# A change to a kernel

A Trainium2 kernel in raw Bass. Each change is traced through the code before it is run; then its result is given, and at the end why.

## The inputs

From the reference program:

~~~python
D_MODEL = 1024
BATCH = 1
SEQ = 1024
DEPTH = 1
ML_H = 4
ML_HD = D_MODEL // 8
ML_W = ML_H * ML_HD
ML_CONV = 4
ML_CHUNK = 64
ATT_H = 8
ATT_KV = 2
ATT_HD = 64
ATT_W = ATT_H * ATT_HD
WINDOW = 128
ATT_BLOCK = WINDOW
ROPE_THETA = 10000.0
MIX_W = ML_W + ATT_W
IN_COLS = 4 * ML_W + 2 * ML_H + ATT_W + 2 * ATT_KV * ATT_HD
D_FF = 2816
FFN_CONV = 3
N_MOD = 6
RMS_EPS = 1e-6
HEAD_DIM = 64
N_Q_HEADS = 8
N_KV_HEADS = 2
Q_PER_KV = N_Q_HEADS // N_KV_HEADS
ATTN_WIDTH = N_Q_HEADS * HEAD_DIM
KV_WIDTH = N_KV_HEADS * HEAD_DIM
ROPE_PAIRS = HEAD_DIM // 4
Q_BLOCK = 128
POOL_WINDOWS = (2, 4, 8, 16)
N_POOL_GROUPS = len(POOL_WINDOWS)
POOL_WIDTH = D_MODEL - ATTN_WIDTH
POOL_GROUP_DIM = POOL_WIDTH // N_POOL_GROUPS
MIX_WIDTH = ATTN_WIDTH + POOL_WIDTH
IN_WIDTH = ATTN_WIDTH + 2 * KV_WIDTH + POOL_WIDTH
D_FF_2 = ((8 * D_MODEL // 3 + 255) // 256) * 256
GRID_W = 64
EPS = 1e-6
_drawn_inputs = setup_inputs
def setup_inputs(seed=0):
    out = dict(first_inputs(seed))
    for name, value in second_inputs(seed + 1).items():
        if name != "x":
            out[name + "_2"] = value
    return out
def setup_inputs(seed=0):
    import zlib
    import numpy as np
    out = dict(_drawn_inputs(seed))
    spreads = {}
    factors = {'pre_mix_g': 3.751,
     'ml_conv_b': 8.0,
     'ml_i_b': 200.0,
     'ml_norm_g': 7.46,
     'attn_sinks': 8.0,
     'attn_norm_g': 4.042,
     'post_mix_g': 3.787,
     'pre_ffn_g': 2.773,
     'ffn_conv_b': 6.994,
     'post_ffn_g': 3.962,
     'norm1_g_2': 2.774,
     'q_norm_g_2': 8.0,
     'k_norm_g_2': 8.0,
     'pool_b_2': 6.442,
     'pool_scale_2': 3.127,
     'norm2_g_2': 7.709}
    for name, (base, spread) in spreads.items():
        noise = np.random.default_rng([zlib.crc32(name.encode()), seed]).standard_normal(out[name].shape)
        drawn = base * np.exp(spread * noise) if base else spread * noise
        out[name] = __import__('jax').numpy.asarray(drawn.astype(out[name].dtype))
    for name, factor in factors.items():
        out[name] = (out[name] * factor).astype(out[name].dtype)
    return out
~~~

## The kernel

This version passes the check below. Parts that the changes do not touch are left out, as marked.

~~~python
import math
from contextlib import ExitStack
import concourse.bass as bass
from concourse import mybir
F32 = mybir.dt.float32
F32R = mybir.dt.float32r
ALU = mybir.AluOpType
ACT = mybir.ActivationFunctionType
AX = mybir.AxisListType
P = 128
D = 1024
T = 1024
DK = D // P
NB = T // P
HALF = 512
# ... lines 16 to 19 left out
GATE_COL = 4 * ML_W
# ... lines 21 to 23 left out
RING = 4
RAW = 2
AHEAD = 2
# ... lines 27 to 48 left out
    def __init__(self, off, i=None, per=0):
        self.off, self.i, self.per = off, i, per
# ... lines 51 to 54 left out
    def half(self, mul=1, add=0):
        return At(self.off // 2, self.i, self.per // 2).val(mul, add)
# ... lines 57 to 67 left out
    def __init__(self, eng, sem, start):
        self.eng, self.sem, self.n, self.box = eng, sem, start[0], start
    def step(self, ins):
        ins.then_inc(self.sem, 1)
        self.n += 1
        self.box[0] = self.n
    def wait(self, back=0):
        if self.n - back > 0:
            self.eng.wait_ge(self.sem, self.n - back)
    def link(self, ins):
        self.step(ins)
        self.wait()
def block_kernel(nc, a, out):
    ctx = ExitStack()
    with ctx:
# ... lines 83 to 85 left out
        def sem(name):
            if name not in sems:
                sems[name] = cleared.pop() if cleared else ctx.enter_context(nc.semaphore(name))
            return sems[name]
# ... lines 90 to 97 left out
        par = sb("par", [P, 384])
        mod = sb("mod", [P, 48])
        coef = sb("coef", [P, 48])
        identF = sb("identF", [P, P])
        onesF = sb("onesF", [P, P])
# ... lines 103 to 105 left out
        small = sb("small", [P, 64])
        identR = sb("identR", [P, P], F32R)
# ... lines 108 to 113 left out
        with nc.sbuf_tensor("row_hi", [P, RING * D], F32) as row_hi:
            pass
        whi = sb("whi", [P, RING, D], F32R)
        with nc.sbuf_tensor("row_lo", [P, RING * D], F32) as row_lo:
            pass
        wlo = sb("wlo", [P, RING, D], F32R)
        with nc.sbuf_tensor("chunk_work", [P, DK * T], F32) as chunk_work:
            pass
        hhi = sb("hhi", [P, DK, T], F32R)
        with nc.sbuf_tensor("lead_work", [P, DK * T], F32) as lead_work:
            pass
        hlo = sb("hlo", [P, DK, T], F32R)
        cbuf = sb("cbuf", [P, 4, T])
# ... lines 127 to 144 left out
        ps = [ctx.enter_context(nc.psum_tensor(f"ps{i}", [P, T], F32)) for i in range(4)]
        up, down = ps[0:2], ps[2:4]
        quad = [up[0], up[1], down[0], down[1]]
        x_park = nc.dram_tensor("x_park", (P, DK, T), F32, kind="Internal").ap()
# ... lines 149 to 151 left out
        hi_done, lo_done = sem("weights_hi"), sem("weights_lo")
        used = sem("tiles_multiplied")
        up_free = sem("up_free")
        s_dve, s_pool = sem("dve_step"), sem("pool_step")
        dve_n, pool_n = [0], [0]
# ... lines 157 to 190 left out
        def split_lo(dve, w):
            dve.wait_ge(hi_done, w.val(add=1 + RAW))
            hi, lo, src = whi[:, w.off % RING, :], wlo[:, w.off % RING, :], raw[:, w.off % RAW, :]
            if head_kind(w):
                for b in range(2):
                    hi_b, lo_b, src_b = head_parts(hi, lo, src, head_kind(w), b)
                    ins = nc.vector.tensor_tensor(lo_b, src_b, hi_b.bitcast(F32), ALU.subtract)
# ... lines 198 to 225 left out
        def tile_source(w):
            o = w.off
            if o < T_OUT:
                r = o - T_IN
                shift = 20 if r < 2 else 14 if r < 6 else -6 if r < 14 else -2 if r < 18 else -10
# ... lines 231 to 241 left out
        def product(pe, acc, w):
            s = w.off % RING
            pe.wait_ge(lo_done, w.val(add=1 + RAW))
            for hf in range(2):
                tok = slice(hf * HALF, (hf + 1) * HALF)
                for k in range(DK):
                    ws = slice(k * P, (k + 1) * P)
# ... lines 249 to 253 left out
        def half(h):
            return slice(h * HALF, (h + 1) * HALF)
        def product_by_tiles(pe, acc, w, between, passed=None):
            s = w.off % RING
            pe.wait_ge(lo_done, w.val(add=1 + RAW))
            for k in range(DK):
                if k in between:
                    between[k]()
                ws = slice(k * P, (k + 1) * P)
# ... lines 263 to 271 left out
        def product_half(acc, w, h, ks=range(DK)):
            s, tok = w % RING, half(h)
            for k in ks:
                ws = slice(k * P, (k + 1) * P)
# ... lines 276 to 279 left out
        def par_col(name, j=0, n=1):
            return par[:, PAR[name] + j:PAR[name] + j + n]
        def sum_squares(acc, sq, first, last):
            for hf in range(2):
                tok = slice(hf * HALF, (hf + 1) * HALF)
                mm = nc.tensor.matmul(acc[:, tok], onesF[:, :], sq[:, tok], start=first, stop=last)
            return mm
        def reduce_ada(bank, at, acc):
            for j in range(DK):
# ... lines 289 to 320 stand in the diff
        qg_scaled = coef[:, 36:37]
        gbias, eps, sinks_in, csig = small[:, 18:19], small[:, 19:20], small[:, 24:32], small[:, 32:40]
        s_par, s_small, s_c = sem("params_loaded"), sem("small_loaded"), sem("c_loaded")
        s_x = [sem(f"x_loaded{i}") for i in range(2)]
        s_ada = [sem(f"ada_loaded{i}") for i in range(len(ada_slots))]
# ... lines 326 to 336 stand in the diff
            if k == 0:
                return nc.vector.tensor_scalar(acc, row, csil[:, 0:1], None, ALU.mult)
            return nc.vector.scalar_tensor_tensor(out=acc, in0=row, scalar=csil[:, k:k + 1], in1=acc,
                                                  op0=ALU.mult, op1=ALU.add)
        def modulate(seg, sums):
            return nc.vector.tensor_tensor(mod[:, seg * DK:(seg + 1) * DK], sums, par[:, seg * DK:(seg + 1) * DK], ALU.add)
        def gains(c, gain, seg):
            return nc.vector.scalar_tensor_tensor(out=coef[:, 8 * c:8 * c + 8], in0=mod[:, 8 * seg:8 * seg + 8],
                                                  scalar=1.0 if seg in (1, 4) else 0.0, in1=par_col(gain, 0, 8),
                                                  op0=ALU.add, op1=ALU.mult)
# ... lines 347 to 437 stand in the diff
                ch = Chain(pool, s_pool, pool_n)
                for m in (par_in, identF, onesF, pairF, pairQ, causal, selF, band):
                    ch.step(nc.gpsimd.memset(m[tuple([slice(None)] * len(m.shape))], 1.0 if m is onesF else 0.0))
                ch.step(nc.gpsimd.memset(eps, EPS))
                ch.wait()
# ... lines 443 to 450 left out
                for b in range(4):
                    rows_ = pairQ[32 * b:32 * b + 32, :].rearrange("p (s h x) -> p s h x", s=2, h=2)
                    ch.link(nc.gpsimd.memset(rows_[:, :, b % 2, :], 1.0))
                for b in range(2):
                    select(band[:, b, :], [[-1, 2 * P]], P, 1, fill=NEG, op=ALU.is_ge)
# ... lines 456 to 523 stand in the diff
                srcs = {"ffn_conv_w01": a["ffn_conv_w"][0, 0:2, :].rearrange("t (j p) -> (t j) p", p=P),
                        "ffn_conv_w2": a["ffn_conv_w"][0, 2:3, :].rearrange("t (j p) -> (t j) p", p=P),
# ... lines 526 to 528 left out
                for name, k in PAR_ROWS:
                    if not name.startswith("pad"):
                        src = srcs[name] if name in srcs else a[name].rearrange("a (j p) -> (a j) p", p=P)
                        act.dma_start(par_in[r % P:r % P + k, r // P, :], src).then_inc(s_par, 16)
# ... lines 533 to 584 stand in the diff
                self.scaled_y, self.keep, self.back_parts = scaled_y, keep, back_parts
                self.shifted = sem(name + "_shifted") if keep is not None and shift is not None else None
                self.src, self.gain, self.shift, self.full = src, gain, shift, full
                self.y, self.y_gain, self.x_in, self.x_back = y, y_gain, x_in, x_back
                self.rounds = 2 if y is not None else 1
                self.squared = [sem(f"{name}_squares{r}") for r in range(self.rounds)]
                self.added = [sem(f"{name}_squares_added{r}") for r in range(self.rounds)]
                self.summed = [sem(f"{name}_sums{r}") for r in range(self.rounds)]
                self.rstd_done = [sem(f"{name}_rstd{r}") for r in range(self.rounds)]
                self.log_done, self.logs = sem(name + "_logs"), 0
                self.scaled, self.op_hi, self.op_lo = (sem(name + x) for x in ("_scaled", "_hi", "_lo"))
                self.parked = sem(name + "_x_parked")
                if self.rounds == 2:
                    self.y_scaled, self.x_sum = (sem(name + x) for x in ("_y_scaled", "_added"))
            def operand(self, k, tok):
                return cbuf[:, k % 2, tok] if self.keep is None else self.keep[:, k, tok]
            def sums(self, r, h):
                return up[r][:, half(h)]
            def slot(self, r, k):
# ... lines 604 to 606 left out
            def count(self, r, k, h, first):
                full = self.full if r == 0 else 0
                last = DK if first == 0 else self.n_total(r)
# ... lines 610 to 639 left out
            def pe_sums(self, pe, r, h):
                first = self.n_total(r)
# ... lines 642 to 674 left out
            def dve_operands(self, dve, h, ks):
                tok, n0 = half(h), h * DK
                for k in ks:
# ... lines 678 to 685 left out
                    if k >= 1:
                        j = k - 1
                        dve.wait_ge(self.op_hi, n0 + j + 1)
                        if self.shift is None or self.shifted:
                            ins = nc.vector.tensor_tensor(hlo[:, j, tok], self.operand(j, tok),
                                                          hhi[:, j, tok].bitcast(F32), ALU.subtract)
                        else:
                            ins = nc.vector.scalar_tensor_tensor(
# ... lines 694 to 797 left out
        def exponents(dve, c):
            dve.wait_ge(rows_in[c // 2], 16)
            nc.vector.tensor_tensor(row_bc[:, :, tok(c)], row_bc[:, :, tok(c)],
                                    causal[:, :].unsqueeze(1).to_broadcast([P, ML_H, P]), ALU.add).then_inc(masked, 1)
# ... lines 802 to 809 left out
        def stage_heads(sp):
# ... lines 811 to 814 left out
            for h in range(2):
                src = [a[n][0].rearrange("(a b j) -> b a j", a=2, b=2) for n in ("q_norm_g_2", "k_norm_g_2")]
                dst = (head_gains[0].rearrange("(b h a j) -> h b a j", b=2, h=2, a=2)[h],
                       head_gains[1].rearrange("(h b a j) -> h b a j", b=2, h=2, a=2)[h])
# ... lines 819 to 827 stand in the diff
                    if n == 0:
# ... lines 829 to 839 left out
                if t == N_IN - 1:
                    sp.wait_ge(rows_stored, 16)
                    sp.wait_ge(late_reduced, 6 - ADA_FIRST)
# ... lines 843 to 846 left out
                    sp.wait_ge(gains_stored, 16)
# ... lines 848 to 854 stand in the diff
                for k in range(DK):
# ... lines 856 to 859 left out
            for t in range(2, N_IN):
                pe.wait_ge(up_free, t + 1)
# ... lines 862 to 878 left out
        def in_act(act):
            def rotate(r):
                if r:
                    act.wait_ge(rope_step, 3 * r)
                for quarter in (0, 32, 64, 96):
                    src, dst = slice(quarter, quarter + 32), slice(quarter ^ 32, (quarter ^ 32) + 32)
                    nc.scalar.activation(turned_sin[dst, :], cbuf[src, ROPED[r] % 4, :], ACT.Copy,
                                         scale=-1.0 if quarter & 32 else 1.0).then_inc(rotated, 1)
            norm_mix.act(act)
            act.wait_ge(gate_loaded, 32)
            nc.scalar.activation(gate_w[:, :, 0, :], gateF[:, :, :], ACT.Copy).then_inc(gate_hi, 1)
            for t in range(2):
                split_hi(act, At(t + AHEAD))
            for t in range(N_IN):
                if t >= 2:
                    split_hi(act, At(t + AHEAD))
                if 4 <= t < 8:
                    n = t - 4
                    act.wait_ge(rope_step, 3 * n + 6)
# ... lines 898 to 903 stand in the diff
                        nc.scalar.preload_act_table_set(LN_EXP)
# ... lines 905 to 911 left out
                if kind == "qkv":
                    if t >= 4:
                        act.wait_ge(spilled[t % 4], 16)
                    nc.scalar.activation(c, acc, ACT.Copy).then_inc(up_free, 1)
                    act.wait_ge(up_free, t + 3)
                    act.sem_inc(raw_copied, 1)
                elif kind == "conv":
# ... lines 919 to 923 left out
                    nc.scalar.activation(c, acc, ACT.Identity, scale=conv_w(t - 6, 3),
                                         bias=par_col("ml_conv_b", t - 6)).then_inc(tap, 1)
# ... lines 926 to 955 left out
        def in_dve(dve):
            n = [0]
            def link(ins):
                ins.then_inc(g_dve, 1)
                n[0] += 1
                dve.wait_ge(g_dve, n[0])
# ... lines 962 to 1085 left out
        weights_, key_tok, scaled = ([work(ML_H, P) for _ in range(2)] for _ in range(3))
# ... lines 1087 to 1110 left out
        c_turned, c_tokens, c_weights, c_values, c_gain = (
            sem("chunk_" + x) for x in ("turned", "tokens", "weights", "values", "gains"))
# ... lines 1113 to 1411 left out
                def pe(self, pe):
                    for c in range(NB):
                        mm = nc.tensor.transpose(down[0][:, c * P:(c + 1) * P], va[:, c * P:(c + 1) * P], identF[:, :])
                    mm.then_inc(S["vturned"], 1)
# ... lines 1416 to 1750 left out
                            nc.vector.tensor_copy(sink_pos, sinks_in).then_inc(S["sinks"], 1)
# ... lines 1752 to 1788 left out
            def __init__(self, keys):
                self.keys = keys
            def sp(self, sp, first_query):
                in_sp(sp)
                chunk_sp(sp, first_query)
# ... lines 1794 to 1804 left out
            def pe(self, pe):
                in_pe(pe)
                self.last_turn = chunk_pe(pe, self.keys)
                pe.wait_ge(c_scaled, NB)
# ... lines 1809 to 1817 left out
            def __init__(self):
                self.squared, self.added, self.summed, self.log_done, self.rstd_done = (
                    sem("mix_" + x) for x in ("squares", "squares_added", "sums", "logs", "rstd"))
                self.product = sem("mix_products")
                self.op_hi, self.op_lo, self.lows = sem("mix_hi"), sem("mix_lo"), DK + 4
                self.u0 = n_up[0]
# ... lines 1824 to 1827 left out
            def sums(self, h):
                return down[1][:, half(1)] if h == 0 else down[0][:, half(0)]
# ... lines 1830 to 1896 left out
            def low(self, dve, j):
                dve.wait_ge(self.op_hi, j + 1)
                nc.vector.tensor_tensor(hlo[:, j, :], self.tile(j), hhi[:, j, :].bitcast(F32), ALU.subtract)\
                  .then_inc(self.op_lo, 1)
# ... lines 1901 to 1922 left out
            def __init__(self, name, base, lead, norm, back):
                self.base, self.lead, self.norm, self.back = base, lead, norm, back
                self.u0 = n_up[0]
                n_up[0] += DK
                self.first_half = sem(name + "_first_halves")
            def sp(self, sp):
                sp.wait_ge(self.lead.op_lo, self.lead.lows)
                sp.dma_start(xt, x_park).then_inc(self.back, 16)
                for t in range(4, DK + 4):
                    load(sp, At(self.base + t), tile_source(At(self.base + t)))
# ... lines 1933 to 2027 left out
        kept = ar(32, DK, T)
# ... lines 2029 to 2053 left out
                self.down_sums = nc.dram_tensor(name + "_sums", (self.Q, P, HALF), F32, kind="Internal").ap()
# ... lines 2055 to 2079 left out
            def step(self, n, e):
                return 7 * n + (e if n else self.FIRST.index(e)) + 1
# ... lines 2082 to 2409 left out
                nc.vector.tensor_tensor(self.wl(e), self.weight(j, e), self.wh(e).bitcast(F32), ALU.subtract).then_inc(F["wlo"], 1)
# ... lines 2411 to 2419 left out
                nc.vector.tensor_tensor(self.hid[p], acc, g, ALU.mult).then_inc(self.F["first"], 1)
# ... lines 2421 to 2863 left out
                nc.vector.tensor_tensor(self.hid[p], v, g, ALU.mult).then_inc(self.F["first"], 1)
# ... lines 2865 to 3034 left out
        x_back = hhi[:, :, :].bitcast(F32)
# ... lines 3036 to 3050 left out
            def __init__(self):
                self.loaded, self.given, self.step, self.mean = (
                    sem("pool_" + x) for x in ("in", "given", "steps", "means"))
                self.product_done, self.biased, self.steps = sem("pool_out"), sem("pool_bias"), 0
            def sp(self, sp):
                sp.dma_start(edge_t, a["edge"]).then_inc(self.loaded, 16)
                sp.dma_start(pool_wt, a["pool_w_2"][0].rearrange("g c d -> c g d")).then_inc(self.loaded, 16)
            def link(self, pool, ins):
                ins.then_inc(self.step, 1)
                self.steps += 1
                pool.wait_ge(self.step, self.steps)
# ... lines 3062 to 3123 left out
        tables, squared, summed, logs, roots, normed, turned, stepped, q_hi, q_lo, passed = (
            sem("rope2_" + x) for x in ("tables", "squares", "sums", "logs", "rstd", "normed", "rotated", "steps",
                                        "hi", "lo", "passed"))
# ... lines 3127 to 3131 left out
            def __init__(self, keys):
                self.keys = keys
# ... lines 3134 to 3190 left out
                def turn():
                    pe.wait_ge(normed, 5)
                    self.keys.pe(pe)
# ... lines 3194 to 3339 left out
            def __init__(self):
                self.op_hi, self.op_lo, self.lows = sem("mix2_hi"), sem("mix2_lo"), DK
                self.order = (6, 7, 0, 1, 5, 2, 3, 4)
# ... lines 3343 to 3350 left out
            def low(self, dve, j):
                dve.wait_ge(self.op_hi, self.order.index(j) + 1)
                nc.vector.tensor_tensor(hlo[:, j, :], self.tile(j), hhi[:, j, :].bitcast(F32), ALU.subtract)\
                  .then_inc(self.op_lo, 1)
# ... lines 3355 to 3489 left out
            def __init__(self):
                self.turned, self.copied, self.stored = sem("out_turned"), sem("out_copied"), sem("out_stored")
                self.left, self.right = sem("out_left_turned"), sem("out_right_turned")
                self.right_copied, self.act_left, self.dve_left = sem("out_right_copied"), sem("out_act_left"), sem("out_dve_left")
# ... lines 3494 to 3499 left out
            def turn(self, o, k, b):
                return nc.tensor.transpose(o, xt[:, k, b * P:(b + 1) * P], identF[:, :])
# ... lines 3502 to 3585 left out
    given = {**{n: _np.ascontiguousarray(inputs[n]) for n in _INS}, "rope": rope, "edge": edge}
# ... lines 3587 to 3593 left out
~~~

## The check

Each version is built for the chip and then run in the instruction-level simulator with its race detector on. The run must end, and the outputs must be finite and agree with the reference within bounds. A version can fail by a data race, a semaphore race, a deadlock, NaN or inf, wrong values, a read of memory that it has not written, or a refusal by the build. The simulator fills memory that was never written with NaN and refuses most reads of bytes that still belong to an earlier tile.

## Change 1, to the kernel above

~~~diff
--- before.py
+++ after.py
@@ -289,32 +289,15 @@
                 mm = nc.tensor.matmul(bank[:, at + j:at + j + 1], acc[:, j * P:(j + 1) * P], onesF[:, 0:1],
                                       start=True, stop=True)
             return mm
-        def pair_products(pe, w, op_lo, u0, after_two=None):
-            for t in range(2):
-                pe.wait_ge(up_free, u0 + t + 1)
-                pe.wait_ge(lo_done, w + t + 1 + RAW)
-            for k in range(DK):
-                if k == 2 and after_two:
-                    after_two(pe)
-                pe.wait_ge(op_lo, k + 1)
-                for t in range(2):
-                    s = (w + t) % RING
-                    ws = slice(k * P, (k + 1) * P)
-                    for hf in range(2):
-                        tok = slice(hf * HALF, (hf + 1) * HALF)
-                        o = up[t][:, tok]
-                        nc.tensor.matmul(o, whi[:, s, ws], hhi[:, k, tok], start=(k == 0), stop=False)
-                        nc.tensor.matmul(o, whi[:, s, ws], hlo[:, k, tok], start=False, stop=False)
-                        mm = nc.tensor.matmul(o, wlo[:, s, ws], hhi[:, k, tok], start=False, stop=(k == DK - 1))
-                    if k == DK - 1:
-                        mm.then_inc(used, 1)
         xt = ar(0, DK, T)
         xin = ar(32, NB, D)
-        ada_acc = [ar(64, D), chunk_work[:, 7 * D:8 * D]]
-        ada_slots = [cbuf[:, i, :] for i in range(2)] + [chunk_work[:, i * D:(i + 1) * D] for i in range(7)]
-        ada_slots += [v[:, i * D:(i + 1) * D] for v in (row_hi, row_lo) for i in (2, 3)]
+        ada_acc = ar(64, D)
+        ada_slots = [chunk_work[:, i * D:(i + 1) * D] for i in range(DK)] + [cbuf[:, i, :] for i in range(2)]
+        ada_slots += [v[:, i * D:(i + 1) * D] for v in (row_hi, row_lo) for i in (2, 3)] + [xin[:, i, :] for i in range(2)]
         c_in = lead_work[0:DK, 7 * T:7 * T + P]
-        c_turned = up[1][:, 0:DK]
+        mod_sums, params_out = [down[1][:, 0:DK], down[0][:, 0:DK]], down[1][:, HALF:HALF + 384]
+        zeros = small[:, 56:64]
+        c_turned = down[1][:, T - DK:T]
         par_in = ar(68, 3, P)
         band = gateF[:, :, :].rearrange("p a b -> p (a b)").rearrange("p (b k) -> p b k", b=2)
         csil, sinks, qg, kg = small[:, 0:8], small[:, 8:16], small[:, 16:17], small[:, 17:18]
@@ -326,11 +309,40 @@
         ada_added, ada_reduced = sem("ada_added"), sem("ada_reduced")
         par_turned, par_copied, c_done = sem("params_turned"), sem("params_copied"), sem("c_turned")
         x_turned, x_copied, x_squared, x_summed = sem("x_turned"), sem("x_copied"), sem("x_squared"), sem("x_summed")
-        squares, x_sums = lead_work[:, :].rearrange("p (k t) -> p k t", t=T), up[0][:, :]
+        x_unit = lead_work[:, :].rearrange("p (k t) -> p k t", t=T)
+        square_out, square_sums, token_rstd = x_unit[:, DK - 2, :], small[:, 40:48], small[:, 48:56]
+        rstd_blocks, rstd_all = cbuf[:, 2, :], cbuf[:, 3, :]
+        rstd_sums = up[0][:, :]
+        turned_to = [up[1], down[0], up[0], up[1], down[0], up[1], down[0], up[1]]
+        x_copied_late, x_scaled = sem("x_copied_late"), sem("x_scaled")
+        rstd_logs, rstd_tokens, rstd_spread, rstd_kept = (sem("rstd_" + x) for x in ("logs", "tokens", "spread", "kept"))
+        ada_multiplied, sums_zero, mod_ready = sem("ada_multiplied"), sem("sums_zeroed"), sem("mod_ready")
         gate_zero, gate_loaded, gate_hi = sem("gate_zeroed"), sem("gate_loaded"), sem("gate_hi")
         sinks_scaled, c_sig, consts = sem("sinks_scaled"), sem("c_sigmoid"), sem("constants_made")
         n_par = sum(not n.startswith("pad") for n, _ in PAR_ROWS)
         ADA_FIRST = 2
+        ADA_PE = 13
+        def half_rows(n):
+            h, k = n // DK, n % DK
+            return a["w_ada"][0][k * P:(k + 1) * P, 0:2 * D].rearrange("p (s c) -> p s c", s=2)[:, :, h * HALF:(h + 1) * HALF]
+        def multiply_ada(pe, n):
+            sums = mod_sums[n // DK]
+            if n % DK == 0:
+                nc.tensor.matmul(sums, onesF[:, :], zeros, start=True, stop=False)
+            pe.wait_ge(s_ada[n], 16)
+            for j in range(DK):
+                mm = nc.tensor.matmul(sums[:, j:j + 1], ada_slots[n][:, j * P:(j + 1) * P], csil[:, n % DK:n % DK + 1],
+                                      start=False, stop=(n == DK - 1 and j == DK - 1))
+            mm.then_inc(ada_multiplied, 1)
+        def modulate_half(h):
+            def part(v):
+                return v.rearrange("p (s h j) -> p h s j", s=2, h=2)[:, h, :, :]
+            return nc.vector.tensor_tensor(part(mod[:, 0:2 * DK]),
+                                           mod_sums[h].rearrange("p (s j) -> p s j", s=2),
+                                           part(par[:, 0:2 * DK]), ALU.add)
+        def gains_half(h):
+            return nc.vector.scalar_tensor_tensor(out=coef[:, 4 * h:4 * h + 4], in0=mod[:, DK + 4 * h:DK + 4 * h + 4],
+                                                  scalar=1.0, in1=par_col("pre_mix_g", 4 * h, 4), op0=ALU.add, op1=ALU.mult)
         def ada_rows(seg, k):
             return a["w_ada"][0][k * P:(k + 1) * P, seg * D:(seg + 1) * D]
         def add_ada_row(acc, row, k):
@@ -347,91 +359,95 @@
         LN_EXP = "natural_log_exp_and_others"
         def coef_col(c, k):
             return coef[:, 8 * c + k:8 * c + k + 1]
-        class Norm:
-            def __init__(self, name, src, gain, shift, y=None, y_gain=None, x_in=None, x_back=None, given=None, park=True):
-                self.name, self.src, self.gain, self.shift = name, src, gain, shift
-                self.y, self.y_gain, self.x_in, self.x_back = y, y_gain, x_in, x_back
-                self.given, self.park = given, park
-                self.sq_done, self.sum_done = sem(name + "_squares"), sem(name + "_sums")
-                self.x_sum, self.log_done, self.rstd_done = sem(name + "_added"), sem(name + "_logs"), sem(name + "_rstd")
-                self.parked, self.scaled = sem(name + "_x_parked"), sem(name + "_scaled")
-                self.op_hi, self.op_lo = sem(name + "_hi"), sem(name + "_lo")
-                self.rounds = 2 if y is not None else 1
-                self.sums = [given] if y is None else [given, up[0][:, :]]
-                self.rstd = [cbuf[:, 2, :], cbuf[:, 3, :]]
+        class FirstNorm:
+            def __init__(self):
+                self.parked, self.scaled = sem("norm_mix_x_parked"), sem("norm_mix_scaled")
+                self.op_hi, self.op_lo = sem("norm_mix_hi"), sem("norm_mix_lo")
             def sp(self, sp):
-                if self.park:
-                    if self.y is not None:
-                        sp.wait_ge(self.x_sum, DK)
-                    sp.dma_start(x_park, self.src).then_inc(self.parked, 16)
-            def act_rstd(self, act, r):
-                nc.scalar.activation(self.rstd[r], self.sums[r], ACT.Ln, bias=eps, scale=1.0 / D).then_inc(self.log_done, 1)
-                act.wait_ge(self.log_done, r + 1)
-                nc.scalar.activation(self.rstd[r], self.rstd[r], ACT.Exp, scale=-0.5).then_inc(self.rstd_done, 1)
+                sp.dma_start(x_park, xt).then_inc(self.parked, 16)
+            def value(self, k):
+                return x_unit[:, 4 + k, :] if k < 4 else cbuf[:, k % 2, :]
+            def pe(self, pe):
+                for n in range(DK, DK + 3):
+                    multiply_ada(pe, n)
+                for t in range(2):
+                    pe.wait_ge(up_free, t + 1)
+                    pe.wait_ge(lo_done, t + 1 + RAW)
+                for k in range(DK):
+                    if k == 4:
+                        pe.wait_ge(ada_added, DK * 2 - ADA_PE)
+                        for j in range(DK):
+                            mm = nc.tensor.matmul(mod_sums[1][:, j:j + 1], ada_acc[:, j * P:(j + 1) * P],
+                                                  onesF[:, 0:1], start=False, stop=(j == DK - 1))
+                        mm.then_inc(ada_reduced, 1)
+                    pe.wait_ge(self.op_lo, k + 1)
+                    for t in range(2):
+                        ws = slice(k * P, (k + 1) * P)
+                        for hf in range(2):
+                            tok = slice(hf * HALF, (hf + 1) * HALF)
+                            o = up[t][:, tok]
+                            nc.tensor.matmul(o, whi[:, t, ws], hhi[:, k, tok], start=(k == 0), stop=False)
+                            nc.tensor.matmul(o, whi[:, t, ws], hlo[:, k, tok], start=False, stop=False)
+                            mm = nc.tensor.matmul(o, wlo[:, t, ws], hhi[:, k, tok], start=False, stop=(k == DK - 1))
+                        if k == DK - 1:
+                            mm.then_inc(used, 1)
+                    if k < ADA_PE - DK - 3:
+                        multiply_ada(pe, DK + 3 + k)
             def act(self, act):
-                last = self.rounds - 1
-                if last == 1:
-                    self.act_rstd(act, 0)
-                    for k in range(DK):
-                        act.wait_ge(self.x_sum, k + 1)
-                        if k >= 2:
-                            act.wait_ge(self.sum_done, k - 1)
-                        nc.scalar.activation(cbuf[:, k % 2, :], self.src[:, k, :], ACT.Square)\
-                          .then_inc(self.sq_done, 1)
-                    act.wait_ge(self.sum_done, DK)
                 for k in range(DK):
-                    act.wait_ge(self.scaled, last * DK + k + 1)
-                    if self.shift is None:
-                        ins = nc.scalar.activation(hhi[:, k, :], cbuf[:, k % 2, :], ACT.Copy)
+                    if k < 4:
+                        ins = nc.scalar.activation(hhi[:, k, :], x_unit[:, k, :], ACT.Identity, scale=coef_col(0, k),
+                                                   bias=mod[:, k:k + 1])
                     else:
-                        ins = nc.scalar.activation(hhi[:, k, :], cbuf[:, k % 2, :], ACT.Identity, bias=self.shift(k))
+                        act.wait_ge(self.scaled, k + 1)
+                        ins = nc.scalar.activation(hhi[:, k, :], self.value(k), ACT.Identity, bias=mod[:, k:k + 1])
                     ins.then_inc(self.op_hi, 1)
-                if self.park:
-                    act.wait_ge(self.parked, 16)
-            def pe(self, pe):
-                if self.rounds == 2:
-                    for k in range(DK):
-                        pe.wait_ge(self.sq_done, k + 1)
-                        sum_squares(self.sums[1], cbuf[:, k % 2, :], k == 0, k == DK - 1).then_inc(self.sum_done, 1)
-            def pe_pair(self, pe, w, u0):
-                pair_products(pe, w, self.op_lo, u0)
             def dve(self, dve):
-                src, y, last = self.src, self.y, self.rounds - 1
-                if y is not None:
-                    dve.wait_ge(self.rstd_done, 1)
-                    for k in range(DK + 1):
-                        if k < DK:
-                            nc.vector.scalar_tensor_tensor(out=y[:, k, :], in0=y[:, k, :], scalar=self.y_gain(k),
-                                                           in1=self.rstd[0], op0=ALU.mult, op1=ALU.mult)\
-                              .then_inc(self.scaled, 1)
-                        if k == 1:
-                            dve.wait_ge(self.x_back, 16)
-                        if k >= 1:
-                            dve.wait_ge(self.scaled, k)
-                            nc.vector.tensor_tensor(src[:, k - 1, :], self.x_in[:, k - 1, :], y[:, k - 1, :],
-                                                    ALU.add).then_inc(self.x_sum, 1)
-                dve.wait_ge(self.rstd_done, last + 1)
-                for k in range(DK + 1):
+                def value(k):
+                    if k < 4:
+                        ins = nc.vector.tensor_scalar(self.value(k), x_unit[:, k, :], coef_col(0, k), mod[:, k:k + 1],
+                                                      ALU.mult, ALU.add)
+                    else:
+                        if k >= 6:
+                            dve.wait_ge(self.op_lo, k - 1)
+                        ins = nc.vector.scalar_tensor_tensor(out=self.value(k), in0=xt[:, k, :], scalar=coef_col(0, k),
+                                                             in1=rstd_all, op0=ALU.mult, op1=ALU.mult)
+                    ins.then_inc(self.scaled, 1)
+                def low(k):
+                    dve.wait_ge(self.scaled, k + 1)
+                    dve.wait_ge(self.op_hi, k + 1)
+                    if k < 4:
+                        ins = nc.vector.tensor_tensor(hlo[:, k, :], self.value(k), hhi[:, k, :].bitcast(F32), ALU.subtract)
+                    else:
+                        ins = nc.vector.scalar_tensor_tensor(out=hlo[:, k, :], in0=self.value(k), scalar=mod[:, k:k + 1],
+                                                             in1=hhi[:, k, :].bitcast(F32), op0=ALU.add, op1=ALU.subtract)
+                    ins.then_inc(self.op_lo, 1)
+                def add_row(n):
+                    first = n == ADA_PE
+                    dve.wait_ge(s_ada[n], 16)
+                    if first:
+                        ins = nc.vector.tensor_scalar(ada_acc, ada_slots[n], csil[:, n % DK:n % DK + 1], None, ALU.mult)
+                    else:
+                        dve.wait_ge(ada_added, n - ADA_PE)
+                        ins = nc.vector.scalar_tensor_tensor(out=ada_acc, in0=ada_slots[n], scalar=csil[:, n % DK:n % DK + 1],
+                                                             in1=ada_acc, op0=ALU.mult, op1=ALU.add)
+                    ins.then_inc(ada_added, 1)
+                for k in range(4):
+                    value(k)
+                    low(k)
+                    if k >= 1:
+                        add_row(ADA_PE + k - 1)
+                dve.wait_ge(ada_reduced, 1)
+                modulate_half(1).then_inc(mod_ready, 1)
+                dve.wait_ge(mod_ready, 1)
+                gains_half(1).then_inc(mod_ready, 1)
+                dve.wait_ge(mod_ready, 2)
+                for k in range(4, DK + 1):
                     if k < DK:
-                        if k >= 2:
-                            dve.wait_ge(self.op_lo, k - 1)
-                        nc.vector.scalar_tensor_tensor(out=cbuf[:, k % 2, :], in0=src[:, k, :], scalar=self.gain(k),
-                                                       in1=self.rstd[last], op0=ALU.mult, op1=ALU.mult)\
-                          .then_inc(self.scaled, 1)
-                    if k >= 1:
-                        j = k - 1
-                        dve.wait_ge(self.op_hi, j + 1)
-                        if self.shift is None:
-                            ins = nc.vector.tensor_tensor(hlo[:, j, :], cbuf[:, j % 2, :],
-                                                          hhi[:, j, :].bitcast(F32), ALU.subtract)
-                        else:
-                            ins = nc.vector.scalar_tensor_tensor(
-                                out=hlo[:, j, :], in0=cbuf[:, j % 2, :], scalar=self.shift(j),
-                                in1=hhi[:, j, :].bitcast(F32), op0=ALU.add, op1=ALU.subtract)
-                        ins.then_inc(self.op_lo, 1)
-                if self.park:
-                    dve.wait_ge(self.parked, 16)
-        norm_mix = Norm("norm_mix", xt, lambda k: coef_col(0, k), lambda k: mod[:, k:k + 1], given=x_sums)
+                        value(k)
+                    if k > 4:
+                        low(k - 1)
+        norm_mix = FirstNorm()
         with nc.Block("setup") as block:
             @block.gpsimd
             def _(pool):
@@ -456,68 +472,65 @@
                     select(band[:, b, :], [[1, 2 * P]], -1, -1, fill=NEG, op=ALU.is_ge)
                 ch.link(nc.gpsimd.memset(band[:, 0, 0:P], NEG))
                 nc.gpsimd.memset(small[:, 20:21], 0.0).then_inc(consts, 1)
+                pool.dma_start(sinks_in, a["attn_sinks"].partition_broadcast(P)[:, 0, :]).then_inc(s_small, 16)
+                pool.dma_start(small[0:4, 18:19], a["ml_i_b"].rearrange("a p -> p a")).then_inc(s_small, 16)
+                pool.dma_start(small[32:36, 18:19], a["ml_f_b"].rearrange("a p -> p a")).then_inc(s_small, 16)
             @block.sync
             def _(sp):
                 sp.dma_start(c_in, a["c"].rearrange("a (j p) -> (a j) p", p=P)).then_inc(s_c, 16)
                 xv = a["x"][0].rearrange("(b p) d -> p b d", p=P)
                 for b in range(2):
                     sp.dma_start(xin[:, 4 * b:4 * b + 4, :], xv[:, 4 * b:4 * b + 4, :]).then_inc(s_x[b], 16)
-                def ada_load(n):
-                    slot = n % len(ada_slots)
-                    sp.dma_start(ada_slots[slot], ada_rows(n // DK, n % DK)).then_inc(s_ada[slot], 16)
-                for n in range(ADA_FIRST * DK):
-                    if n >= len(ada_slots):
-                        sp.wait_ge(ada_added, n - len(ada_slots) + 1)
-                    ada_load(n)
-                for w in range(RAW):
-                    load(sp, At(w), tile_source(At(w)))
-                sp.dma_start(sinks_in, a["attn_sinks"].partition_broadcast(P)[:, 0, :]).then_inc(s_small, 16)
-                sp.dma_start(small[0:4, 18:19], a["ml_i_b"].rearrange("a p -> p a")).then_inc(s_small, 16)
-                sp.dma_start(small[32:36, 18:19], a["ml_f_b"].rearrange("a p -> p a")).then_inc(s_small, 16)
-                sp.wait_ge(gate_zero, 1)
-                for g in range(2):
-                    src = a["w_in"][0].rearrange("(k p) c -> p k c", p=P)[:, :, GATE_COL + 4 * g:GATE_COL + 4 * g + 4]
-                    sp.dma_start(gateF[:, :, 32 * g:32 * g + 4], src).then_inc(gate_loaded, 16)
-                for w in range(RAW, 4):
-                    load(sp, At(w), tile_source(At(w)))
+                for n in range(2 * DK):
+                    if n == 4:
+                        for w in range(RAW):
+                            load(sp, At(w), tile_source(At(w)))
+                    if n == 2 * DK - 2:
+                        sp.wait_ge(x_turned, DK)
+                        sp.wait_ge(x_squared, NB)
+                    sp.dma_start(ada_slots[n].rearrange("p (s c) -> p s c", s=2), half_rows(n)).then_inc(s_ada[n], 16)
             @block.tensor
             def _(pe):
                 pe.sem_inc(used, RING)
                 pe.wait_ge(s_pool, 10)
                 pe.wait_ge(s_c, 16)
                 nc.tensor.transpose(c_turned, c_in, identF[0:DK, 0:DK]).then_inc(c_done, 1)
-                def params():
-                    pe.wait_ge(s_par, 16 * n_par)
-                    for c in range(3):
-                        mm = nc.tensor.transpose(up[1][:, HALF + c * P:HALF + (c + 1) * P], par_in[:, c, :], identF[:, :])
-                    mm.then_inc(par_turned, 1)
-                def turn(k):
-                    if k >= 2:
-                        pe.wait_ge(x_copied, k - 1)
-                    for b in range(NB):
-                        if k == 0 and b % 4 == 0:
-                            pe.wait_ge(s_x[b // 4], 16)
-                        mm = nc.tensor.transpose(down[k % 2][:, b * P:(b + 1) * P], xin[:, b, k * P:(k + 1) * P],
-                                                 identF[:, :])
-                    mm.then_inc(x_turned, 1)
-                def sums(k):
-                    pe.wait_ge(x_squared, k + 1)
-                    mm = sum_squares(x_sums, squares[:, k, :], k == 0, k == DK - 1)
-                    if k == DK - 1:
-                        mm.then_inc(x_summed, 1)
-                turn(0)
-                turn(1)
-                params()
-                for k in range(DK):
-                    if k + 2 < DK:
-                        turn(k + 2)
-                    sums(k)
-                    if k == 4:
-                        pe.wait_ge(ada_added, DK)
-                        reduce_ada(up[1], 0, ada_acc[0]).then_inc(ada_reduced, 1)
-                pe.wait_ge(par_copied, 1)
-                pe.wait_ge(ada_added, 2 * DK)
-                reduce_ada(up[1], HALF, ada_acc[1]).then_inc(ada_reduced, 1)
+                def turn(k, blocks):
+                    for b in blocks:
+                        mm = nc.tensor.transpose(turned_to[k][:, b * P:(b + 1) * P], xin[:, b, k * P:(k + 1) * P], identF[:, :])
+                    if blocks[-1] == NB - 1:
+                        mm.then_inc(x_turned, 1)
+                for b in range(2):
+                    pe.wait_ge(s_x[b], 16)
+                    for k in range(3):
+                        turn(k, range(4 * b, 4 * b + 4))
+                pe.wait_ge(sums_zero, 1)
+                pe.wait_ge(c_sig, 2)
+                multiply_ada(pe, 0)
+                pe.wait_ge(x_copied, 1)
+                turn(3, range(NB))
+                multiply_ada(pe, 1)
+                pe.wait_ge(s_par, 16 * n_par)
+                for c in range(3):
+                    mm = nc.tensor.transpose(params_out[:, c * P:(c + 1) * P], par_in[:, c, :], identF[:, :])
+                mm.then_inc(par_turned, 1)
+                pe.wait_ge(x_copied, 2)
+                turn(4, range(NB))
+                multiply_ada(pe, 2)
+                pe.wait_ge(x_copied, 4)
+                pe.wait_ge(rstd_spread, 1)
+                for hf in range(2):
+                    mm = nc.tensor.matmul(rstd_sums[:, half(hf)], onesF[:, :], rstd_blocks[:, half(hf)], start=True, stop=True)
+                mm.then_inc(x_summed, 1)
+                turn(5, range(NB))
+                multiply_ada(pe, 3)
+                pe.wait_ge(x_copied_late, 1)
+                turn(6, range(NB))
+                multiply_ada(pe, 4)
+                pe.wait_ge(x_copied_late, 2)
+                turn(7, range(NB))
+                for n in range(5, DK):
+                    multiply_ada(pe, n)
             @block.scalar
             def _(act):
                 act.wait_ge(s_pool, 1)
@@ -533,52 +546,67 @@
                     r += k
                 act.sem_inc(hi_done, RAW)
                 act.sem_inc(up_free, 2)
+                nc.scalar.preload_act_table_set(LN_EXP)
                 act.wait_ge(c_done, 1)
-                nc.scalar.activation(csig, c_turned, ACT.Sigmoid).then_inc(c_sig, 1)
-                nc.scalar.preload_act_table_set(LN_EXP)
-                act.wait_ge(consts, 1)
-                act.wait_ge(s_pool, pool_n[0])
-                nc.scalar.activation(identR[:, :], identF[:, :], ACT.Copy).then_inc(consts, 1)
-                nc.scalar.activation(bandR[:, :, :], band, ACT.Copy).then_inc(consts, 1)
-                for k in range(DK):
+                nc.scalar.activation(csig, c_turned, ACT.Exp, scale=-1.0).then_inc(c_sig, 1)
+                for b in range(NB):
+                    act.wait_ge(s_x[b // 4], 16)
+                    if b:
+                        act.wait_ge(x_squared, b)
+                    nc.scalar.activation(square_out, xin[:, b, :], ACT.Square, accum_out=square_sums[:, b:b + 1])\
+                      .then_inc(x_squared, 1)
+                    if b == 3:
+                        act.wait_ge(consts, 1)
+                        act.wait_ge(s_pool, pool_n[0])
+                        nc.scalar.activation(identR[:, :], identF[:, :], ACT.Copy).then_inc(consts, 1)
+                        nc.scalar.activation(bandR[:, :, :], band, ACT.Copy).then_inc(consts, 1)
+                act.wait_ge(x_squared, NB)
+                nc.scalar.activation(token_rstd, square_sums, ACT.Ln, bias=eps, scale=1.0 / D).then_inc(rstd_logs, 1)
+                act.wait_ge(rstd_logs, 1)
+                nc.scalar.activation(token_rstd, token_rstd, ACT.Exp, scale=-0.5).then_inc(rstd_tokens, 1)
+                for k in range(4, DK):
                     act.wait_ge(x_turned, k + 1)
-                    nc.scalar.activation(xt[:, k, :], down[k % 2][:, :], ACT.Copy).then_inc(x_copied, 1)
-                    act.wait_ge(x_copied, k + 1)
-                    nc.scalar.activation(squares[:, k, :], xt[:, k, :], ACT.Square).then_inc(x_squared, 1)
-                for w in range(AHEAD):
-                    split_hi(act, At(w))
-                act.wait_ge(x_summed, 1)
-                norm_mix.act_rstd(act, 0)
+                    nc.scalar.activation(xt[:, k, :], turned_to[k][:, :], ACT.Copy).then_inc(x_copied_late, 1)
+                    if k == 4:
+                        act.wait_ge(x_summed, 1)
+                        nc.scalar.activation(rstd_all, rstd_sums, ACT.Copy).then_inc(rstd_kept, 1)
+                    elif k < 4 + 1 + AHEAD:
+                        split_hi(act, At(k - 5))
             @block.vector
             def _(dve):
                 dve.sem_inc(lo_done, RAW)
+                ch = Chain(dve, s_dve, dve_n)
+                nc.vector.memset(zeros, 0.0).then_inc(sums_zero, 1)
                 dve.wait_ge(c_sig, 1)
-                ch = Chain(dve, s_dve, dve_n)
-                ch.link(nc.vector.tensor_tensor(csil, csig, c_turned, ALU.mult))
+                ch.link(nc.vector.tensor_scalar(csig, csig, 1.0, 1e37, ALU.add, ALU.min))
+                ch.link(nc.vector.reciprocal(csig, csig))
+                nc.vector.tensor_tensor(csil, csig, c_turned, ALU.mult).then_inc(c_sig, 1)
+                dve.wait_ge(s_small, 16 * 3)
+                nc.vector.tensor_scalar(sinks, sinks_in, -1.0, None, ALU.mult).then_inc(sinks_scaled, 1)
+                for k in range(4):
+                    dve.wait_ge(x_turned, k + 1)
+                    nc.vector.tensor_copy(xt[:, k, :], turned_to[k][:, :]).then_inc(x_copied, 1)
+                dve.wait_ge(rstd_tokens, 1)
+                nc.vector.tensor_tensor(rstd_blocks.rearrange("p (b t) -> p b t", t=P),
+                                        identF[:, :].unsqueeze(1).to_broadcast([P, NB, P]),
+                                        token_rstd.unsqueeze(2).to_broadcast([P, NB, P]), ALU.mult).then_inc(rstd_spread, 1)
+                dve.wait_ge(par_turned, 1)
+                nc.vector.tensor_copy(par[:, :], params_out).then_inc(par_copied, 1)
+                dve.wait_ge(x_summed, 1)
+                for k in range(4):
+                    if k == 0:
+                        dve.wait_ge(x_copied, 4)
+                    nc.vector.tensor_tensor(x_unit[:, k, :], xt[:, k, :], rstd_sums, ALU.mult).then_inc(x_scaled, 1)
                 dve.wait_ge(consts, 3)
                 nc.vector.memset(gateF[:, :, :], 0.0).then_inc(gate_zero, 1)
-                for n in range(ADA_FIRST * DK):
-                    slot, k = n % len(ada_slots), n % DK
-                    dve.wait_ge(s_ada[slot], 16 * (n // len(ada_slots) + 1))
-                    if k:
-                        dve.wait_ge(ada_added, n)
-                    add_ada_row(ada_acc[n // DK], ada_slots[slot], k).then_inc(ada_added, 1)
-                    if n == 3:
-                        dve.wait_ge(par_turned, 1)
-                        nc.vector.tensor_copy(par[:, :], up[1][:, HALF:HALF + 384]).then_inc(par_copied, 1)
-                    if n == 12:
-                        dve.wait_ge(par_copied, 1)
-                        dve.wait_ge(ada_reduced, 1)
-                        ch.link(modulate(0, up[1][:, 0:DK]))
                 for w in range(AHEAD):
                     split_lo(dve, At(w))
-                dve.wait_ge(ada_reduced, 2)
-                ch.link(modulate(1, up[1][:, HALF:HALF + DK]))
-                ch.step(gains(0, "pre_mix_g", 1))
+                dve.wait_ge(par_copied, 1)
                 ch.step(nc.vector.tensor_tensor(coef[:, 32:36], par_col("pool_b_2", 0, 4), par_col("pool_scale_2", 0, 4),
                                                 ALU.mult))
-                dve.wait_ge(s_small, 16 * 3)
-                nc.vector.tensor_scalar(sinks, sinks_in, -1.0, None, ALU.mult).then_inc(sinks_scaled, 1)
+                dve.wait_ge(ada_multiplied, DK)
+                ch.link(modulate_half(0))
+                ch.step(gains_half(0))
         class HalfNorm:
             def __init__(self, name, src, gain, shift, full, y=None, y_gain=None, x_in=None, x_back=None,
                          scaled_y=None, keep=None, back_parts=1):
@@ -819,9 +847,15 @@
                 for d, s in zip(dst, src):
                     sp.dma_start(d, s).then_inc(heads_staged, 16)
         def in_sp(sp):
-            norm_mix.sp(sp)
+            for w in range(RAW, 4):
+                load(sp, At(w), tile_source(At(w)))
+            sp.wait_ge(gate_zero, 1)
+            for g in range(2):
+                src = a["w_in"][0].rearrange("(k p) c -> p k c", p=P)[:, :, GATE_COL + 4 * g:GATE_COL + 4 * g + 4]
+                sp.dma_start(gateF[:, :, 32 * g:32 * g + 4], src).then_inc(gate_loaded, 16)
             sp.dma_start(cos_1, a["rope"][:, 0, :]).then_inc(tables_in, 16)
             sp.dma_start(sin_1, a["rope"][:, 1, :]).then_inc(tables_in, 16)
+            norm_mix.sp(sp)
             for t in range(4, N_IN + 4):
                 load(sp, At(t), tile_source(At(t)))
                 for n in late_at(t - 2):
@@ -848,7 +882,7 @@
                     for c in range(1, 4):
                         gain_load(sp, c)
         def in_pe(pe):
-            norm_mix.pe_pair(pe, 0, 0)
+            norm_mix.pe(pe)
             pe.wait_ge(gate_hi, 2)
             for hf in range(2):
                 tok = slice(hf * HALF, (hf + 1) * HALF)
@@ -898,6 +932,8 @@
                     if n >= 2:
                         act.wait_ge(hi_stored[n % 2], 32)
                         act.wait_ge(query_lo, n - 1)
+                    if n == 0:
+                        act.wait_ge(norm_mix.parked, 16)
                     nc.scalar.activation(query_hi_of[n % 2], cbuf[:, (t - 2) % 4, :], ACT.Copy).then_inc(query_hi, 1)
                 if t in (EXP_FROM + 1, EXP_FROM + 2):
                     if t == EXP_FROM + 1:
~~~

### Trace

1. Hunks in order.
   - Hunk 1 drops `pair_products`. It makes `ada_acc` one buffer at `ar(64)` and gives 16 `ada_slots`: chunk_work 0-7, cbuf 0-1, row_hi and row_lo 2-3, xin 0-1. It also places `mod_sums`, `params_out` and `c_turned` in `down`.
   - Hunk 2 adds semaphores, `half_rows`, `multiply_ada`, `modulate_half` and `gains_half`.
   - Hunk 3 replaces `Norm` by `FirstNorm`.
   - Hunk 4 rewrites setup for pool, sp and pe.
   - Hunk 5 rewrites part of act, and dve.
   - Hunk 6 moves the weight and gate loads into `in_sp` and the park behind the table loads. Hunk 7 calls `norm_mix.pe`. Hunk 8 puts a `parked` wait in `in_act` at n = 0.

2. Do the half rows meet the right columns? `half_rows(n)` views 2D columns as s=2 and takes 512 at h. A slot then holds s=0 in j 0-3 and s=1 in j 4-7. `modulate_half(h)` views `mod_sums[h]` as (s j) with j=4 and `par[:, 0:16]` as (s h j). For h=1, s=1, j=0 the source column is D+512, which is mod index 12, and `mod[:, DK + 4]` is 12. The indices agree.

3. Accumulation bits. `multiply_ada` at n=0 starts with `start=True` over 8 columns of zeros, then uses `start=False`. The bank is the first half of down[1]. Could another start clear it? Parameter transposes go to down[1] 512-895 and c_turned to 1016-1023, both in the other bank. Turns use up[0], up[1] and down[0] only. For n=8 the bank is down[0] first half, in the next block, with no turn there. The final sums use `start=False` over written columns. Each sum is kept.

4. Who adds which row? PE takes 0-7 in setup, then 8, 9, 10, then `k < 2` gives 11 and 12. DVE takes 13, 14 and 15 at k=1, 2, 3. `pe.wait_ge(ada_added, DK * 2 - ADA_PE)` is 3. All sixteen are counted once.

5. Setup turns.
   - k=0,1,2 go to up[1], down[0], up[0].
   - turn(3) into up[1] waits x_copied 1, and turn(4) into down[0] waits 2.
   - `rstd_sums` in up[0] waits 4, past the k=2 copy.
   - turn(5) into up[1] follows 4, turn(6) into down[0] waits late 1, and turn(7) into up[1] waits late 2.
   
   Every reuse has its reader's increment.

6. Can setup stall? PE waits c_sig 2. DVE gives it after ACT's 1, which needs only c_done. DVE then needs three pool DMAs and turns 1-3. Turn 4 (k=3) needs x_copied 1. ACT reaches rstd_tokens from s_x and pool alone. DVE gives rstd_spread, then waits par_turned, which PE gave before its rstd_spread wait. SP stops at n=14 for x_turned 8; PE needs only rows 0-4 before turn(7). No cycle forms.

7. c_turned: ACT reads it, DVE reads it for csil and gives c_sig 2, and PE waits for that before writing the same bank with parameters. The clamp `1e37, ALU.add, ALU.min` keeps reciprocal's input at or below 1e37.

8. rstd. `square_sums[p,b]` is summed per token. `rstd_blocks` is identity times the token value, and ones times that gives r[t,b] on every partition at column b*128+t. Scale 1/D and exponent -0.5 give the right root. DVE's x_unit multiply has only one PSUM input.

9. Question: do two engines meet in up[0]? DVE runs `x_unit[:, k, :], xt[:, k, :], rstd_sums` after x_summed, while ACT runs `rstd_all, rstd_sums` after the same wait. Nothing orders these two reads. The Trainium skill, in its PSUM page, counts ScalarE-read against VectorE-read in one bank and quadrant as a collision on hardware. Neither engine writes the bytes, so as a byte race this is nothing. Whether the simulator treats two readers as a conflict is not shown. It remains the main open risk.

10. FirstNorm relies on the end of setup ordering engines: ACT reads x_unit, coef and mod with no wait. The removed form also sent xt to x_park with no wait on x_copied, though ACT wrote xt in setup. So the passing version needs that same order at the block's end.

11. Tiles k<4. DVE writes value(k) to x_unit[4+k], and low(k) writes hlo[k], the bytes of x_unit[k]. Is ACT done reading them? low waits `self.op_hi, k + 1` and its own scaled k+1. It reads x_unit[4+k], which low(4+k) overwrites only after ada_reduced. PE gives that after waiting op_lo 4. The overlay is ordered.

12. Tiles k>=4. value(4) writes cbuf[0], which held row 8. ada_reduced follows PE's reads of rows 8-12, so it is free. value(6) waits op_lo 5, so low(4) is finished, and low(4) waited for ACT's op_hi 5. value(7) waits 6. The last trip, k=8, runs low(7), and op_lo ends at 8. rstd_all in cbuf[3] is untouched until products finish.

13. Block two for deadlock: PE's first tiles need op_lo 1-4, which DVE gives without needing ada_reduced. DVE's rows 13-15 need only DMAs. ACT waits scaled 5 only after four ungated tiles. PE at k=4 needs ada_added 3, then gives ada_reduced. mod_ready goes 1, 2 on DVE. It runs through.

14. Rows 10-13 lie in whi/wlo slots 2-3. split_hi(At(2)) follows norm_mix.act, which ends only after scaled 8, past ada_reduced. Setup's splits write slots 0 and 1. These slots are safe against the hi split; the position of the lo split in `in_dve` is left out.

15. xin 0-1 are loaded after x_turned 8 and x_squared 8, so both readers are gone. They and ada_acc stay live into the main block, while SP loads cos_1 and sin_1 without a wait. The addresses of those tables are left out. The old order let them run beside DVE's reads of xt, so they are not in xt; nothing printed puts them on xin.

16. The removed ACT and DVE waits on parked leave one at n == 0 before `query_hi_of`. Which other writers reuse xt earlier is left out; none is printed.

17. Gate: gateF is zeroed after consts 3, when band has been read out, and loads wait gate_zero. Pool's small DMAs follow the linked memsets, and DVE waits 48. The semaphore total cannot be formed.

18. Weighing: the printed sums, slots, banks and counts close. Open are the shared read of up[0] (step 9), the table addresses and the thinner parked waits. The riskiest new access is hlo[k] over x_unit[k], closed by `dve.wait_ge(self.op_hi, k + 1)`. The forecast is a pass, with a race or bank conflict as the likeliest alternative.

Verdict before the run: it passes the check (chance of passing: 62 in 100).

### Result

The version failed with a data race.

~~~text
PsumBankConflict: PSUM bank conflict (core 0): DVE READ(ps0) and the earlier Activation READ(ps0) both use PSUM bank 0, partitions 0-31, and nothing orders them: the earlier instruction is Activation instruction #31 and engine DVE is only synchronized with Activation instructions through #29.
Prior Instruction I-353 : ACT Activation wait:S[x_summed]>=1 out=[dt.float32@cbuf_set+3072:[[4096, 128], [1, 1024]]] in=[dt.float32@ps0_set:[[1024, 128], [1, 1024]], 0, 1, 0] func=ActivationFunctionType.Copy  update:S[rstd_kept]++1
Current Instruction I-392 : DVE TensorTensor wait:S[x_copied]>=4 out=[dt.float32@lead_work_set:[[8192, 128], [1, 1024]]] in=[dt.float32@arena_set:[[18176, 128], [1, 1024]], dt.float32@ps0_set:[[1024, 128], [1, 1024]]] op=AluOpType.mult  update:S[x_scaled]++1
~~~

## Trying a fix

Step 9 found it: I-353, the ACT copy into `rstd_all`, and I-392, the DVE multiply into `x_unit`, both read ps0 (`up[0]`) and both follow only `x_summed`. DVE knows ACT through #29, not #31. It must also wait for `rstd_kept`, which the copy already increments.

~~~diff
--- before.py
+++ after.py
@@ -594,4 +594,5 @@
                 nc.vector.tensor_copy(par[:, :], params_out).then_inc(par_copied, 1)
                 dve.wait_ge(x_summed, 1)
+                dve.wait_ge(rstd_kept, 1)
                 for k in range(4):
                     if k == 0:
~~~

The copy completes before any of the four DVE reads of `up[0]`. No cycle forms: of what ACT needs before the copy, `x_turned` 5 and `x_summed` rest on DVE increments, and those are given before the new wait. No printed line puts the other PSUM banks in two engines unordered. The remaining risk is a second fault behind the first, most likely in the left-out table addresses or the later users of `xt`. Chance of passing: 77 in 100.

The patched version passed the check.

The run confirms that, with the copy ordered before the multiplies, the whole check passes; the patched version was not run on a chip. The patch cures the fault. It gives up the overlap of the copy with the multiplies, which is forbidden while both read one bank and quadrant. "both follow only `x_summed`" is too narrow: the multiply also waits for `x_copied` 4, which counts DVE's own copies. No other printed place needs mending.

## Why change 1 failed

The rule is in both the message and the Trainium skill's PSUM page: two engines on one bank and quadrant must be ordered, read against read included. The skill measured ScalarE-read with VectorE-read raising `PSUM_COLLISION` (status 1004) with wrong data, so on a chip the two reads can return wrong data when they overlap in one bank and quadrant. Before the change, setup had one reader of these sums, ACT's `Ln` in `act_rstd`, so nothing could meet it. This kernel was not run on a chip.

The trace in hindsight. Step 9 found the exact pair and called it the main open risk, but did not let it decide the forecast. It said "Neither engine writes the bytes, so as a byte race this is nothing" and "Whether the simulator treats two readers as a conflict is not shown". The page cited there counts two readers on one bank and quadrant as a collision, and the result reports exactly that as a data race. Finding no ordering should have moved the forecast to a data race.

Step 18 then wrote that "the printed sums, slots, banks and counts close", which does not fit the shared read of `up[0]` that it lists as open in its next sentence. It named `hlo[k]` over `x_unit[k]` as the riskiest access although it was ordered.

The recounts of the rows in step 4, the turns in step 5 and the `op_lo` values in step 12 hold, and the patched version passed with them unchanged. Step 6 is too narrow where it says that ACT reaches `rstd_tokens` "from s_x and pool alone": ACT also waits for `c_done`, which PE gives before it waits for anything from ACT or DVE, so no cycle forms there.

To carry over. When a change puts an access by a second engine on a PSUM bank and quadrant, a read as much as a write and whichever columns it touches, look for a chain of waits from one access to the other. A shared wait on the producer does not order two readers against each other, and ScalarE and VectorE reads of one bank and quadrant collide when they overlap in time.
